# A change to a kernel

A Trainium2 kernel in Tile. Each change is traced through the code before it is run; then its result is given, and at the end why.

## The inputs

From the reference program:

~~~python
D_MODEL = 1024
BATCH = 1
SEQ = 512
DEPTH = 2
F32 = jnp.float32
N_BRANCHES = 4
BRANCH_WIDTH = 512
NORM_EPS = 1e-6
CHUNK = 64
GLA_HEADS = 4
GLA_DK = 64
GLA_DV = BRANCH_WIDTH // GLA_HEADS
GLA_KEY = GLA_HEADS * GLA_DK
GLA_RANK = 16
GLA_GATE_TEMP = 16.0
RET_HEADS = 4
RET_DK = 64
RET_DV = BRANCH_WIDTH // RET_HEADS
RET_KEY = RET_HEADS * RET_DK
ROPE_BASE = 10000.0
LRU_BLOCKS = 8
LRU_BLOCK_DIM = BRANCH_WIDTH // LRU_BLOCKS
CONV_WIDTH = 4
LRU_C = 8.0
S5_GROUP = 16
S5_GROUPS = BRANCH_WIDTH // S5_GROUP
S5_STATE = 64
S5_BLOCK = 128
IN_SIZES = (GLA_KEY, GLA_KEY, BRANCH_WIDTH, GLA_RANK, BRANCH_WIDTH,
            RET_KEY, RET_KEY, BRANCH_WIDTH, BRANCH_WIDTH,
            BRANCH_WIDTH, BRANCH_WIDTH,
            BRANCH_WIDTH, BRANCH_WIDTH)
IN_COLS = sum(IN_SIZES)
kernel_name = 'hybrid_gla_retnet_rglru_s5_gated_merge'
~~~

The reference program's inputs, by name, type and shape:

~~~text
x: float32 [1, 512, 1024]
norm_gain: float32 [2, 1024]
w_in: float32 [2, 1024, 5136]
gla_w_lr: float32 [2, 16, 256]
gla_b_lr: float32 [2, 256]
gla_norm_gain: float32 [2, 512]
ret_norm_gain: float32 [2, 512]
ret_norm_bias: float32 [2, 512]
lru_conv_w: float32 [2, 4, 512]
lru_conv_b: float32 [2, 512]
lru_w_a: float32 [2, 8, 64, 64]
lru_b_a: float32 [2, 512]
lru_w_x: float32 [2, 8, 64, 64]
lru_b_x: float32 [2, 512]
lru_lambda: float32 [2, 512]
s5_a_re: float32 [2, 32, 64]
s5_a_im: float32 [2, 32, 64]
s5_b_re: float32 [2, 32, 64, 16]
s5_b_im: float32 [2, 32, 64, 16]
s5_c_re: float32 [2, 32, 16, 64]
s5_c_im: float32 [2, 32, 16, 64]
s5_d: float32 [2, 512]
s5_log_dt: float32 [2, 32]
s5_glu_w: float32 [2, 512, 512]
s5_glu_b: float32 [2, 512]
w_merge_gate: float32 [2, 4, 1024, 1024]
w_branch: float32 [2, 4, 512, 1024]
w_out: float32 [2, 1024, 1024]
final_norm_gain: float32 [1024]
~~~

## The kernel

This version passes the check below. Parts that the changes do not touch are left out, as marked.

~~~python
from contextlib import ExitStack
from math import factorial as fac
import numpy as np
import concourse.bacc as bacc
import concourse.bass as bass
import concourse.tile as tile
from concourse import mybir
from concourse.bass_utils import run_bass_kernel_spmd
F32 = mybir.dt.float32
F32R = mybir.dt.float32r
I32 = mybir.dt.int32
AF = mybir.ActivationFunctionType
ALU = mybir.AluOpType
ADD, SUB, MUL = ALU.add, ALU.subtract, ALU.mult
AX = mybir.AxisListType
DEPTH, T, D, W = 2, 512, 1024, 512
P, NT, KD, KW = 128, 4, 8, 4
EPS = 1e-6
HEADS, DK, DV = 4, 64, 128
GROUPS = 32
NE = 8
# ... lines 22 to 28 left out
def chunk_plan():
# ... lines 30 to 37 left out
    def w(mat, col0):
        for kq in range(4):
            plan.append(("w", mat, col0, kq))
# ... lines 41 to 46 left out
    def merge(b):
        for m in range(8):
            plan.append(("c", f"g{b}", m * 128))
            if m % 2 == 1:
                plan.append(("b", f"b{b}", (m - 1) * 128))
    win("gv", "t")
    win("gg", "c")
    win("gq", "c")
    win("gk", "c")
    win("su", "c")
# ... lines 57 to 66 left out
    plan.append(("b", "glu", 0))
    plan.append(("b", "glu", 256))
# ... lines 69 to 86 left out
def hybrid_kernel(tc, x, wch, wgv, pcols, wlr, lrubd, s5a, s5bc, s5d, gains, ident_d, smask_d, rmask_d, rope_d,
                  gtab_d, perm_d, out, dbg=None):
    nc = tc.nc
    act, dve, pool, pe, sp = nc.scalar, nc.vector, nc.gpsimd, nc.tensor, nc.sync
    es = ExitStack()
    cp = es.enter_context(tc.tile_pool(name="const", bufs=1))
# ... lines 93 to 97 left out
    dp = es.enter_context(tc.tile_pool(name="dram", bufs=1, space=bass.MemoryType.DRAM))
    es.enter_context(tc.manual_schedule(engines={mybir.EngineType.PE}))
    uid = [0]
    def nm(s):
        uid[0] += 1
        return f"{s}_{uid[0]}"
# ... lines 104 to 107 left out
    def one(tag, shape, dt=F32, bufs=1):
        return sm.tile(list(shape), dt, tag=tag, name=nm(tag), bufs=bufs)
# ... lines 110 to 113 left out
    def pss(shape=(P, 512)):
        return pp.tile(list(shape), F32, tag="ps", name=nm("ps"))
    def const(shape, dt=F32):
        return cp.tile(list(shape), dt, name=nm("c"))
    def dump(name, ap):
        if dbg is not None and name in dbg:
            sp.dma_start(dbg[name], ap)
# ... lines 121 to 126 stand in the diff
        sp.dma_start(t, src[tt * P:(tt + 1) * P, :])
        return t
    def load_gain(i):
        t = big("S4", [P, D])
        sp.dma_start(t, gains[i:i + 1, :].to_broadcast([P, D]))
        return t
    neghalf = const([P, 4])
    dve.memset(neghalf, -0.5)
    ebase = const([P, 36])
    dve.memset(ebase, float(np.float32(np.e)))
    one_col = const([P, 1])
    dve.memset(one_col, 1.0)
    warm = const([P, 1])
    act.activation(warm, one_col, AF.Exp)
    sgn = const([P, 2])
    dve.memset(sgn[:64, 0:1], -1.0)
    dve.memset(sgn[64:, 0:1], 1.0)
    dve.memset(sgn[:64, 1:2], 1.0)
    dve.memset(sgn[64:, 1:2], -1.0)
    gcol = const([P, 2])
    for h in range(HEADS):
        dve.memset(gcol[64 * (h % 2):64 * (h % 2) + 64, h // 2:h // 2 + 1], float(GAMMA[h] ** 64))
# ... lines 149 to 162 stand in the diff
        def add(self, gen, wait=0):
            g = [self.now + wait, gen]
            self.gens.append(g)
            return g
        def _step(self, g):
            try:
                g[0] = self.now + (next(g[1]) or 1)
# ... lines 170 to 184 left out
    queue = [(l, j) for l in range(DEPTH) for j in range(NCH)]
# ... lines 186 to 188 left out
    def emit_raw():
# ... lines 190 to 192 left out
        sp.dma_start(raw, wch[l, j] if j > 1 else wgv[l, j])
        raws[nxt[0]] = raw
        nxt[0] += 1
    def emit_split(i):
        raw = raws.pop(i)
        hi = wp.tile(list(raw.shape), F32R, tag="hi", name=nm("hi"), bufs=WB)
        lo = wp.tile(list(raw.shape), F32R, tag="lo", name=nm("lo"), bufs=WB)
        act.activation(hi, raw, AF.Copy)
# ... lines 201 to 211 left out
    def get_weight(kind, mat):
# ... lines 213 to 218 left out
        return ready.pop((l, j))
    def mm3(ps, parts, per=2):
        n = len(parts)
        for i, (lh, ll, rh, rl) in enumerate(parts):
# ... lines 223 to 227 left out
    def split(dst_h, dst_l, src, scale=None):
        if scale is None:
            act.activation(dst_h, src, AF.Copy)
            dve.tensor_tensor(dst_l, src, dst_h.bitcast(F32), SUB)
        else:
            act.activation(dst_h, src, AF.Copy, scale=scale)
            dve.scalar_tensor_tensor(dst_l, src, scale, dst_h.bitcast(F32), op0=MUL, op1=SUB)
    def rstd_of(ss, n, scale):
        ms = tiny([P, n])
        dve.tensor_scalar(ms, ss, scale, EPS, op0=MUL, op1=ADD)
# ... lines 238 to 255 left out
    def turn_to_u(hg, tt, uh, ul):
        for j in range(2):
# ... lines 258 to 260 left out
            src = ps.rearrange("p (k t) -> p k t", k=4)
# ... lines 262 to 268 left out
    def proj_t(evac, mat="in", n=256, before=None):
# ... lines 270 to 273 left out
        per = 512 // n
        for tp in range(NT // per):
# ... lines 276 to 278 left out
            for j in range(per):
                ts = slice((per * tp + j) * P, (per * tp + j + 1) * P)
# ... lines 281 to 283 left out
    def proj_w(evac, mat, xh, xl, between=None, sets=((0, 1), (2, 3))):
        ws = []
        for tts in sets:
            ps = {}
            for kq in range(4):
                if kq == len(ws):
                    ws.append([w.rearrange("p (k c) -> p k c", k=2) for w in get_weight("w", mat)])
                for tt in tts:
                    ts = slice(tt * P, (tt + 1) * P)
# ... lines 293 to 307 left out
        act.activation(t, ps, AF.Tanh, scale=0.5)
        dve.scalar_tensor_tensor(dst, t, 1.0, ps, op0=ADD, op1=MUL)
    def s5_params(l, pc):
# ... lines 311 to 320 left out
        step, el = ev[:, :32], ev[:, 32:36]
        q = one("q64", [P, 6, 4])
        d, wv, w2, pv, mx = q[:, 0], q[:, 1], q[:, 2], q[:, 3], q[:, 4]
# ... lines 324 to 330 left out
        dve.scalar_tensor_tensor(pv, pv, 1.0, wv, op0=ADD, op1=MUL)
# ... lines 332 to 338 left out
        mag, th, n, r, z, ps_, pc_, sn, cs, abr, abi, t0, den, fre, fim, t1 = (w[:, i] for i in range(16))
# ... lines 340 to 387 left out
        ca = one("s5ca", [P, 2, 5, G])
        va = one("s5va", [P, 2, 4, G])
# ... lines 390 to 400 left out
        for tau in range(4):
            k = 3 - tau
            dve.tensor_copy(va[:, 0, tau], ca[:, 0, k])
            dve.tensor_scalar(va[:, 1, tau], ca[:, 1, k], sgn[:, 0:1], None, op0=MUL)
        dve.tensor_scalar(ca[:, 0], ca[:, 0], sgn[:, 1:2], None, op0=MUL)
        bt = one("s5bt", [P, 2, G, 16])
        at = one("s5at", [P, 2, G, 8])
        c4, sg4 = wx[:, 0], wx[:, 1]
        double(sn, cs, sg4, c4)
        double(sg4, c4, sn, cs)
        dve.tensor_scalar(sg4, sn, sgn[:, 1:2], None, op0=MUL)
        dve.tensor_copy(c4, cs)
        tmp = [one(t, [P, G, 8]) for t in ("sw", "r1", "gt", "cos")]
        def grow(tab, m, c, s):
            b = lambda a: a[:, :, None].to_broadcast([P, G, m])
# ... lines 416 to 422 left out
        for tab, nlev in ((bt, 4), (at, 3)):
            pool.memset(tab[:, 0, :, 0:1], 1.0)
            pool.memset(tab[:, 1, :, 0:1], 0.0)
            for lev in range(nlev):
                grow(tab, 1 << lev, c4, sg4)
                double(sg4, c4, sn, cs)
                dve.tensor_copy(sg4, sn)
                dve.tensor_copy(c4, cs)
        return dict(f=pt, ca=ca, va=va, bt=bt, at=at, spl=spl)
    def s5_scan(l, par, uc, sd, gap):
        st = {}
        def u_of(e):
            return uc[e // 4][:, 2 * (e % 4):2 * (e % 4) + 2]
        def prep(e):
            g0 = 4 * e
            bc = one("bc", [P, 4, 4, 16], bufs=2)
            sp.dma_start(bc, s5bc[l, e])
            Pq, Qq, CP, CQ = (bc[:, i] for i in range(4))
            bb = one("bb", [P, 4, 4, 16])
            def fb(i):
                return par["f"][:, i, g0:g0 + 4, None].to_broadcast([P, 4, 16])
            for dst, a, b, fi in ((0, Pq, Qq, 1), (1, Qq, Pq, 2)):
                pool.tensor_tensor(bb[:, dst], a, fb(0), MUL)
                pool.tensor_tensor(bb[:, 2], b, fb(fi), MUL)
                pool.tensor_tensor(bb[:, dst], bb[:, dst], bb[:, 2], ADD)
            Bb, Bs = bb[:, 0], bb[:, 1]
            va, ca = par["va"], par["ca"]
            x1, x2 = one("x1", [P, 4, 4, 16]), one("x2", [P, 4, 4, 16])
            vc = lambda i: va[:, i, :, g0:g0 + 4].rearrange("p k g -> p g k")[:, :, :, None].to_broadcast([P, 4, 4, 16])
# ... lines 452 to 461 stand in the diff
            pool.tensor_tensor(x1, ce(CP), cc(0), MUL)
            pool.tensor_tensor(x2, ce(CQ), cc(1), MUL)
            pool.tensor_tensor(cazs[e % 3], x1, x2, SUB)
        def angles(e):
            g0 = 4 * e
            cos, sin = one("cos", [P, 4, 8, 16]), one("sin", [P, 4, 8, 16])
            m1 = one("kt", [P, 4, 8, 16])
            ab = lambda i: par["at"][:, i, g0:g0 + 4, :, None].to_broadcast([P, 4, 8, 16])
            bb2 = lambda i: par["bt"][:, i, g0:g0 + 4, None, :].to_broadcast([P, 4, 8, 16])
            pool.tensor_tensor(cos, ab(0), bb2(0), MUL)
            pool.tensor_tensor(m1, ab(1), bb2(1), MUL)
            pool.tensor_tensor(cos, cos, m1, SUB)
            pool.tensor_tensor(sin, ab(0), bb2(1), MUL)
            pool.tensor_tensor(m1, ab(1), bb2(0), MUL)
            pool.tensor_tensor(sin, sin, m1, ADD)
# ... lines 477 to 517 stand in the diff
            gt = one("gt", [P, 4, P])
            for g in range(4):
                dve.tensor_tensor_scan(gt[:, g], par["f"][:, 3, g0 + g:g0 + g + 1].to_broadcast([P, P]), r1[:, g],
                                       0.0, MUL, ADD)
            yield 4
            sw = one("sw", [P, 4, P])
            pin(act.activation(sw[:64], gt[64:], AF.Copy))
            pin(act.activation(sw[64:], gt[:64], AF.Copy))
            hp = one("r1", [P, 4, P])
            dve.tensor_tensor(gt, gt, cos, MUL)
            pool.tensor_tensor(sw, sw, sin, MUL)
# ... lines 529 to 545 stand in the diff
                act.activation(w2, y, AF.Square)
                pool.tensor_scalar(w2, w2, 0.044715, 1.0, op0=MUL, op1=ADD)
                pool.tensor_tensor(w2, w2, y, MUL)
                yield
                act.activation(w2, w2, AF.Tanh, scale=float(np.sqrt(2 / np.pi)))
                dve.scalar_tensor_tensor(y, w2, 1.0, y, op0=ADD, op1=MUL)
        for i in range(NE + 2):
            if i < NE:
                prep(i)
# ... lines 555 to 565 stand in the diff
            if 1 <= i <= NE:
                yield from scan(i - 1)
            yield 2
            next(gelu, None)
    def attention(q, k, kt, v, S, decay, mask, norm, final, gap):
        def scores(t, R):
            for hp in range(2):
                for par in range(2):
                    for c in range(2):
                        cs = slice((2 * t + c) * 64, (2 * t + c) * 64 + 64)
                        pe.matmul(R[par][64 * c:64 * c + 64, hp * 64:hp * 64 + 64], k(64 * par, hp, cs),
# ... lines 577 to 585 stand in the diff
                    for n in ns:
                        r, h = slice(64 * (n % 2), 64 * (n % 2) + 64), 2 * hp + par
                        pe.matmul(R[n % 2][64 * par:64 * par + 64, P + hp * DV:P + hp * DV + DV],
                                  kt[r, n // 2, h * 64:(h + 1) * 64], v[r, n // 2, h * DV:(h + 1) * DV],
                                  start=True, stop=True)
        def update(n, R):
            src = R[n % 2][:, P:3 * P].rearrange("p (a b) -> p a b", a=2)
            if n == 0:
                dve.tensor_copy(S[:, 1], src)
                return
# ... lines 596 to 640 stand in the diff
    uh, ul = big("uh", [P, KD, T], F32R), big("ul", [P, KD, T], F32R)
    ident = const([P, P])
    sp.dma_start(ident, ident_d)
    ht = [load_h(x, 0)]
    gain = load_gain(0)
    emit_raw()
    ht.append(load_h(x, 1))
# ... lines 648 to 650 left out
    for tt in range(NT):
# ... lines 652 to 658 left out
        firsts.append((hg, ss))
# ... lines 660 to 665 left out
    smask = const([P, 64], I32)
    sp.dma_start(smask, smask_d)
    rmask = const([P, 2, 2, 64])
    sp.dma_start(rmask, rmask_d)
    sp.dma_start(perm, perm_d)
    rope = const([P, 2, NT, 64])
    sp.dma_start(rope, rope_d)
    gtab = const([P, 2, HEADS])
    sp.dma_start(gtab, gtab_d)
    def layer_params(l):
        pc = one("pc", [P, NPC], bufs=2)
        sp.dma_start(pc, pcols[l])
        hc = one("hc", [P, 6, 4], bufs=2)
        for i, name in enumerate(("ggain", "rgain", "rbias", "ba", "bx", "gb")):
            pool.tensor_scalar(hc[:, i], pc[:, PC[name][0]:PC[name][0] + 4], 0.5, None, op0=MUL)
        wr = one("kt", [48, 256])
        sp.dma_start(wr, wlr[l])
        wl = one("wlr", [48, 256], F32R)
        act.activation(wl, wr, AF.Copy)
        dve.tensor_tensor(wl[32:], wr[32:], wl[32:].bitcast(F32), SUB)
        sd = one("sd", [P, 16])
        sp.dma_start(sd, s5d[l])
        return pc, hc, wl, sd
    lp = layer_params(0)
    s5p = s5_params(0, lp[0])
    for l in range(DEPTH):
        pc, hc, wlr_sb, sd = lp
        col = lambda name, i: pc[:, PC[name][0] + i:PC[name][0] + i + 1]
        v = big("v8", [P, NT, W])
        lt = one("lt", [P, NT, 48], F32R)
        def evac_gv(tt, ps):
            act.activation(v[:, tt, :256], ps[:, :256], AF.Copy)
            g = ps[:, None, 256:].to_broadcast([P, 2, 16])
            l3 = lt[:, tt].rearrange("p (a r) -> p a r", a=3)
            act.activation(l3[:, 0::2], g, AF.Copy)
# ... lines 701 to 705 left out
        dec = one("dec", [P, 2, 8])
        def gla_decay():
            yield 1
            plr = pss()
            for tt in range(NT):
                pe.transpose(plr[:48, tt * P:(tt + 1) * P], lt[:, tt].bitcast(F32), ident)
            lr = s2([48, T], F32R)
            act.activation(lr, plr[:48], AF.Copy)
            yield 2
            for hp in range(2):
                z = pss()
                pe.matmul(z, wlr_sb[:, hp * P:(hp + 1) * P], lr, start=True, stop=True)
                act.activation(E[:, 1, hp], z, AF.Abs, bias=col("blr", hp))
                dve.tensor_scalar(E[:, 0, hp], z, col("blr", hp), 0.0, op0=ADD, op1=ALU.min)
            act.activation(E[:, 1], E[:, 1], AF.Exp, scale=-1.0)
            act.activation(E[:, 1], E[:, 1], AF.Ln, bias=one_col)
# ... lines 722 to 725 left out
            act.activation(E[:, 0], cum, AF.Exp, scale=1.0 / 16)
            act.activation(E[:, 1], cum, AF.Exp, scale=-1.0 / 16)
            for hp in range(2):
                dve.tensor_copy(dec[:, hp], E[:, 0, hp, 63::64])
                cv = cum[:, hp].rearrange("p (n c) -> p n c", c=64)
                pool.tensor_tensor(kt_[:, hp].rearrange("p (n c) -> p n c", c=64),
                                   cv[:, :, 63:64].to_broadcast([P, 8, 64]), cv, SUB)
            act.activation(kt_, kt_, AF.Exp, scale=1.0 / 16)
        gd = bg.add(gla_decay())
        proj_t(lambda tp, ps: act.activation(v[:, 2 * tp:2 * tp + 2, 256:], ps, AF.Copy))
        sil = big("sil8", [P, 4, T])
        for m in range(4):
            silu2(sil[:, m], proj_c())
        bg.finish(gd)
        for hp in range(2):
            ps = proj_c()
            dve.scalar_tensor_tensor(E[:, 0, hp], ps, DK ** -0.5, E[:, 0, hp], op0=MUL, op1=MUL)
        for hp in range(2):
# ... lines 744 to 747 left out
        S = big("S4", [P, 4, 2, DV])
        def gla_core(E=E, kt_=kt_, v=v, sil=sil, oh=oh, ol=ol, S=S, dec=dec, hc=hc):
            kt = one("kt", [P, NT, 256])
            for t2 in range(2):
                pt = pss([P, 2, 2, P])
                for j in range(2):
                    for hp in range(2):
                        tt = 2 * t2 + j
# ... lines 756 to 763 stand in the diff
                    act.activation(sq[:, par], po[par], AF.Square)
                ss = tiny([P, 2, 2])
                dve.tensor_reduce(ss, sq, axis=AX.X, op=ADD)
                r = rstd_of(ss.rearrange("p a b -> p (a b)"), HEADS, 1.0 / DV).rearrange("p (a b) -> p a b", a=2)
                on = s2([P, 2, 2, DV])
# ... lines 769 to 779 stand in the diff
        gg_ = bg.add(gla_core(), 3)
        uc = [big(f"uc{i}", [P, 8, P]) for i in range(2)]
        for i in range(2):
# ... lines 783 to 792 stand in the diff
            t0 = 4 * (m % 2)
            wbd = one("wbd", [P, 2, P])
            sp.dma_start(wbd, lrubd[l, :, m::4])
            wbh, wbl = one("wbh", [P, 2, P], F32R), one("wbl", [P, 2, P], F32R)
            split(wbh, wbl, wbd)
# ... lines 798 to 800 left out
            act.activation(xc, ps, AF.Identity, scale=cw(3), bias=col("cb", m))
# ... lines 802 to 804 left out
            yield 9
            def gate(i):
                g = psm()
                for n, (a, b) in enumerate(((wbh, xh), (wbh, xl), (wbl, xh))):
# ... lines 809 to 812 left out
            act.activation(tr, pa, AF.Tanh, scale=0.5, bias=hc[:, 3, m:m + 1])
            yield 1
# ... lines 815 to 817 left out
            act.activation(gl, px, AF.Tanh, scale=0.5, bias=hc[:, 4, m:m + 1])
            act.activation(tl, tr, AF.Tanh, scale=spl[:, 0, m:m + 1], bias=spl[:, 0, m:m + 1])
            act.activation(rl, tr, AF.Exp, scale=spl[:, 2, m:m + 1], bias=spl[:, 2, m:m + 1])
# ... lines 821 to 830 left out
            dve.scalar_tensor_tensor(of[:, m], xc, 0.5, of[:, m], op0=MUL, op1=MUL)
        lbs = []
        for m in range(4):
# ... lines 834 to 836 left out
            lbs.append(bg.add(lru_block(m, ps, ofl)))
# ... lines 838 to 840 left out
        s5g = bg.add(s5_scan(l, s5p, uc, sd, 16), 1)
        acc = [None] * KD
        def split_o(of):
            oh, ol = big("oh", [P, KW, T], F32R), big("ol", [P, KW, T], F32R)
            for k in range(KW):
                split(oh[:, k], ol[:, k], of[:, k])
            return oh, ol
        def merge(b, oh, ol, first, finish=None, of=None):
            bw, ts = None, []
            for m in range(KD):
                if m % 2 == 0:
                    for j in range(2):
                        gps = proj_c(f"g{b}")
                        if m == j == 0 and of is not None:
                            oh, ol = split_o(of)
                        ts.append(s2())
                        act.activation(ts[-1], gps, AF.Tanh, scale=0.5)
                    bw = [w.rearrange("p (m k c) -> p m k c", m=2, k=KW) for w in get_weight("b", f"b{b}")]
                t = ts[m]
# ... lines 860 to 871 left out
        krot, qrot = big("c4b", [P, NT, 256]), big("c4a", [P, NT, 256])
        rT = big("e8", [P, 4, T])
        u_hi, u_lo = (lambda k, ts, t=t: t[:, k, ts] for t in (uh, ul))
        def rotate(tt, ps):
            xg = s2([P, 2, HEADS, 64])
            dve.tensor_tensor(xg, ps.rearrange("p (a h d) -> p a h d", a=2, h=HEADS),
                              gtab[:, :, :, None].to_broadcast([P, 2, HEADS, 64]), MUL)
            m1 = s2([P, 2 * HEADS, 2, 32])
# ... lines 880 to 882 left out
            for hf in range(2):
                pool.tensor_tensor(m1[:, :, hf], xv[:, :, 1 - hf],
                                   s[:, hf][:, None, :].to_broadcast([P, 2 * HEADS, 32]), MUL)
            dve.tensor_tensor(xv, xv, c[:, None].to_broadcast([P, 2 * HEADS, 2, 32]), MUL)
            xf = xg.rearrange("p a h d -> p a (h d)")
            mf = m1.rearrange("p (a h) s d -> p a (h s d)", a=2)
            for a, dst in ((1, krot), (0, qrot)):
                dve.tensor_tensor(dst[:, tt], xf[:, a], mf[:, a], ADD)
            def turn():
                yield 14
                pt = pss([P, 4, P])
                for i in range(4):
                    src = (qrot, krot)[i // 2]
                    pe.transpose(pt[:, i], src[:, tt, (i % 2) * P:(i % 2 + 1) * P], ident)
                act.activation(rT[:, :, tt * P:(tt + 1) * P], pt, AF.Copy)
            bg.add(turn())
        proj_w(rotate, "in", u_hi, u_lo)
        rv = big("v8", [P, NT, W])
        proj_w(lambda tt, ps: act.activation(rv[:, tt], ps, AF.Copy), "in", u_hi, u_lo)
        silt = big("sil8", [P, 4, T])
# ... lines 903 to 910 stand in the diff
                    dve.bn_stats(bs[:, h], po[h % 2][:, h // 2])
                    dve.bn_aggr(mv[:, h], bs[:, h])
                r = rstd_of(mv[:, :, 1], HEADS, 1.0)
                on = s2([P, HEADS, DV])
                for h in range(HEADS):
# ... lines 916 to 926 stand in the diff
        rstate = {}
        def start_ret():
            yield 8
            rstate["S"] = big("S4", [P, 4, 2, DV])
            rstate["of"] = big("of8", [P, KW, T])
            yield from ret_core(rstate["S"], rstate["of"])
        dump(f"o_lru{l}", ofl)
        rg = bg.add(start_ret())
        merge(2, None, None, False, of=ofl)
        bg.finish(rg)
        dump(f"o_ret{l}", rstate["of"])
        merge(1, None, None, False, of=rstate["of"])
        sils = [None] * 4
# ... lines 940 to 951 stand in the diff
        for m in range(4):
            split(yh[:, m], yl[:, m], y5n[:, m])
            silu2(of5[:, m], proj_c())
        yhf, ylf = (t.rearrange("p c n t -> p c (n t)") for t in (yh, yl))
        gw = None
        for m in range(4):
# ... lines 958 to 962 left out
            act.activation(t, ps, AF.Tanh, scale=0.25, bias=hc[:, 5, m:m + 1])
# ... lines 964 to 967 left out
        if l < DEPTH - 1:
# ... lines 969 to 971 left out
        def finish(m, t):
            if m % 4 == 0:
                mh.append(big(("v8", "e8")[m // 4], [P, 4, T], F32R))
                ml.append(big(("sil8", "of8")[m // 4], [P, 4, T], F32R))
            dve.tensor_tensor(t, t, acc[m], ADD)
            split(mh[m // 4][:, m % 4], ml[m // 4][:, m % 4], t, scale=0.5)
        mh, ml = [], []
        merge(3, None, None, False, finish, of=of5)
        hsrc = x if l == 0 else h_dram
        ht = [load_h(hsrc, tt) for tt in range(NT)]
        gain = load_gain(l + 1)
        sst = [sum_tile(2) for _ in range(NT)]
        hgs = [hg_tiles(tt) for tt in range(NT)]
        last = l == DEPTH - 1
        if not last:
            uh, ul = big("uh", [P, KD, T], F32R), big("ul", [P, KD, T], F32R)
        for j in range(2):
            cs = slice(j * 512, (j + 1) * 512)
            def evac(tt, ps, j=j, cs=cs):
                dve.tensor_tensor(ht[tt][:, cs], ps, ht[tt][:, cs], ADD)
                sumsq(sst[tt][:, j:j + 1], ht[tt][:, cs])
                (dve if j else pool).tensor_tensor(hgs[tt][j], ht[tt][:, cs], gain[:, cs], MUL)
# ... lines 994 to 996 left out
                if not last:
                    sp.dma_start(h_dram[tt * P:(tt + 1) * P, :], ht[tt])
                    return
                for i in range(2):
                    sp.dma_start(out[tt * P:(tt + 1) * P, i * 512:(i + 1) * 512], hgs[tt][i])
            def between(tt, j=j):
# ... lines 1003 to 1006 left out
            proj_w(evac, "out", lambda k, ts: mh[k // 4][:, k % 4, ts], lambda k, ts: ml[k // 4][:, k % 4, ts], between,
                   sets=((0, 1), (2,), (3,)) if j else ((0, 1), (2, 3)))
        def before(tt, hgs=hgs, uh=uh, ul=ul):
# ... lines 1010 to 1012 left out
def shape_tables():
    i = np.arange(P)
    ident = np.eye(P, dtype=np.float32)
    j, q = i[:, None], i[None, :]
    smask = ((j % 64) <= i[None, :64]).astype(np.int32)
    g = np.array(GAMMA)
    rmask = np.where(((j % 64) <= i[None, :64])[:, None, :], (g ** -64.0)[None, :, None], 0.0)
    rmask = rmask.reshape(P, 2, 2, 64).transpose(0, 2, 1, 3)
    rmask = np.ascontiguousarray(rmask).astype(np.float32)
    half = 32
    inv = (np.float32(10000.0) ** (-np.arange(half, dtype=np.float32) / np.float32(half))).astype(np.float32)
    ang = (np.arange(T, dtype=np.float32)[:, None] * inv[None, :]).astype(np.float32).astype(np.float64)
    c, s = np.cos(ang), np.sin(ang)
# ... lines 1026 to 1033 stand in the diff
    a = {k: np.asarray(v) for k, v in inp.items()}
    wch = np.empty((DEPTH, NCH, P, 1024), np.float32)
    for l in range(DEPTH):
        mats = {"in": a["w_in"][l], "out": a["w_out"][l], "glu": a["s5_glu_w"][l]}
        for b in range(4):
            mats[f"g{b}"] = a["w_merge_gate"][l, b]
            mats[f"b{b}"] = a["w_branch"][l, b]
        for j, e in enumerate(PLAN):
            M = mats[e[1]]
            c0 = e[2]
            if e[0] == "c":
                t = M[:, c0:c0 + 128].reshape(8, P, 128).transpose(1, 0, 2)
            elif e[0] == "w":
                t = M[e[3] * 256:(e[3] + 1) * 256, c0:c0 + 512].reshape(2, P, 512).transpose(1, 0, 2)
            elif e[0] == "t":
                t = M[e[3] * 512:(e[3] + 1) * 512, c0:c0 + 256].reshape(4, P, 256).transpose(1, 0, 2)
            else:
                t = M[:, c0:c0 + 256].reshape(4, P, 2, 128).transpose(1, 2, 0, 3)
            wch[l, j] = t.reshape(P, 1024)
    o, s = OFF["glr"]
    glr = a["w_in"][:, :, o:o + s].reshape(DEPTH, 2, 4, P, 16).transpose(0, 1, 3, 2, 4)
    wgv = np.concatenate([wch[:, :2].reshape(DEPTH, 2, P, 4, 256), glr], 4).reshape(DEPTH, 2, P, 1088)
    wlr = np.concatenate([a["gla_w_lr"]] * 3, 1)
    pc = np.empty((DEPTH, P, NPC), np.float32)
    for name, key in (("blr", "gla_b_lr"), ("ggain", "gla_norm_gain"), ("rgain", "ret_norm_gain"),
# ... lines 1059 to 1061 left out
        pc[:, :, o:o + s] = a[key].reshape(DEPTH, s, P).transpose(0, 2, 1)
    o, s = PC["cw"]
    pc[:, :, o:o + s] = a["lru_conv_w"].reshape(DEPTH, 4, 4, P).transpose(0, 3, 2, 1).reshape(DEPTH, P, 16)
    bd = np.zeros((DEPTH, P, 8, P), np.float32)
    for i, key in enumerate(("lru_w_a", "lru_w_x")):
# ... lines 1067 to 1069 left out
    s5a = np.empty((DEPTH, P, 3, GROUPS), np.float32)
    for h in range(2):
        r = slice(64 * h, 64 * h + 64)
        s5a[:, r, 0] = a["s5_a_re"].transpose(0, 2, 1)
        s5a[:, r, 1] = a["s5_a_im"].transpose(0, 2, 1)
        s5a[:, r, 2] = a["s5_log_dt"][:, None, :]
    br, bi = (a[k].transpose(0, 2, 1, 3) for k in ("s5_b_re", "s5_b_im"))
# ... lines 1077 to 1083 stand in the diff
            "wlr": wlr, "lrubd": bd, "s5a": s5a, "s5bc": s5bc, "s5d": np.ascontiguousarray(s5d), "gains": gains,
            "ident": ident, "smask": smask, "rmask": rmask, "rope": rope, "gtab": gtab, "perm": perm}
def kernel(**inputs):
    ins = layouts(inputs)
    nc = bacc.Bacc("TRN2", target_bir_lowering=False, num_devices=1, dynamic_dma_scratch_size=1024)
    arrays, args = {}, []
    for name, arr in ins.items():
        arrays[f"in_{name}"] = arr
        args.append(nc.dram_tensor(f"in_{name}", arr.shape, mybir.dt.from_np(arr.dtype), kind="ExternalInput").ap())
    args.append(nc.dram_tensor("out_0", (T, D), F32, kind="ExternalOutput").ap())
# ... lines 1094 to 1096 left out
    return np.ascontiguousarray(r.results[0]["out_0"]).reshape(1, T, D)
~~~

## The check

Each version is built for the chip and then run in the instruction-level simulator with its race detector on. The run must end, and the outputs must be finite and agree with the reference within bounds. A version can fail by a data race, a semaphore race, a deadlock, NaN or inf, wrong values, a read of memory that it has not written, or a refusal by the build. The simulator fills memory that was never written with NaN and refuses most reads of bytes that still belong to an earlier tile. Tile gives a tile its slot at its first write; tiles of one tag take their slots in the order in which the code first writes them, while other ready work may be reordered; a deadlock over slots is found when the kernel is built.

## Change 1, to the kernel above

~~~diff
--- before.py
+++ after.py
@@ -121,6 +121,8 @@
     def pin(ins):
         return tc.keep_in_program_order(ins)
     h_dram = dp.tile([T, D], F32, name="h_dram")
+    su_dram = [dp.tile([P, 2, 4, P], F32, name=f"su_dram{i}") for i in range(2)]
+    y_dram = [dp.tile([P, 8, P], F32, name=f"y_dram{i}") for i in range(2)]
     HTAG = ("c4a", "c4b", "uc0", "uc1")
     def load_h(src, tt):
         t = big(HTAG[tt], [P, D])
@@ -149,14 +151,12 @@
     resetm = const([P, 8, 64], mybir.dt.bfloat16)
     pool.memset(resetm, 1.0)
     pool.memset(resetm[:, :, 0:1], 0.0)
-    sczero = const([P, 2, 2, P])
-    vz = const([P, 2, 4, 2, 16])
-    vz3 = const([P, 4, 4, 2, 16])
+    sczero = const([P, 2, 2, 64])
+    pool.memset(sczero, 0.0)
+    vz, vz3 = const([P, 4, 4, 16]), const([P, 4, 4, 16])
     cazs = [const([P, 4, 5, 16]) for _ in range(3)]
-    perm = const([P, P + 2])
-    tzs = [const([P, 2, P]) for _ in range(2)]
-    for t in (sczero, vz3, *tzs):
-        pool.memset(t, 0.0)
+    perm = const([P, 64 + 4])
+    tzs = [const([P, 2, 64]) for _ in range(2)]
     class Bg:
         def __init__(self):
             self.now, self.gens = 0, []
@@ -452,10 +452,9 @@
             ve = lambda t: t[:, :, None, :].to_broadcast([P, 4, 4, 16])
             pool.tensor_tensor(x1, ve(Bb), vc(0), MUL)
             pool.tensor_tensor(x2, ve(Bs), vc(1), MUL)
-            for gg in range(2):
-                pool.tensor_tensor(vz[:, :, :, gg], x1[:, gg::2], x2[:, gg::2], ADD)
-                b3 = lambda t: t[:, gg::2, 3][:, :, None].to_broadcast([P, 2, 4, 16])
-                pool.tensor_tensor(vz3[:, gg::2, :, gg], b3(x1), b3(x2), ADD)
+            pool.tensor_tensor(vz, x1, x2, ADD)
+            b3 = lambda t: t[:, :, 3, None, :].to_broadcast([P, 4, 4, 16])
+            pool.tensor_tensor(vz3, b3(x1), b3(x2), ADD)
             x1, x2 = one("x1", [P, 4, 5, 16]), one("x2", [P, 4, 5, 16])
             cc = lambda i: ca[:, i, :, g0:g0 + 4].rearrange("p k g -> p g k")[:, :, :, None].to_broadcast([P, 4, 5, 16])
             ce = lambda t: t[:, :, None, :].to_broadcast([P, 4, 5, 16])
@@ -477,41 +476,58 @@
             st["cos"] = cos.rearrange("p g a b -> p g (a b)")
             st["sin"] = sin.rearrange("p g a b -> p g (a b)")
         def taps(e):
-            pv = pss([P, 2, P])
+            pv = pss()
+            pk = pv[:, 2 * P:3 * P].rearrange("p (a b) -> p a b", a=2)
+            pv = pv[:, :2 * P].rearrange("p (a b) -> p a b", a=2)
             for pr in range(2):
-                pe.transpose(pv[:, pr], vz[:, pr].rearrange("p a b c -> p (a b c)"), ident)
-            pk = pss([P, 4, 64])
-            for g in range(4):
-                pe.matmul(pk[:, g], vz3[:, g].rearrange("p a b c -> p (a b c)"), cazs[e % 3][:, g, 0:4],
-                          start=True, stop=True)
+                pe.transpose(pv[:, pr], vz[:, 2 * pr:2 * pr + 2].rearrange("p a b c -> p (a b c)"), ident)
             st["taps"] = pv, pk
+        def lags(e):
+            pk = st["taps"][1]
+            for pr in range(2):
+                for gg in range(2):
+                    g = 2 * pr + gg
+                    pe.matmul(pk[64 * gg:64 * gg + 64, pr], vz3[:, g].rearrange("p a b -> p (a b)"),
+                              cazs[e % 3][:, g, 0:4], start=False, stop=True, skip_group_check=True)
         def factors(e):
             pv, pk = st.pop("taps")
-            vt = one("vt", [P, 4, P])
-            for gg in range(2):
-                act.activation(vt[:, gg::2], pv, AF.Copy, scale=perm[:, P + gg:P + gg + 1])
+            vt = one("vt", [P, 2, P])
+            act.activation(vt, pv, AF.Copy)
             st["vt", e] = vt
             tz = tzs[e % 2]
-            tzv = tz.rearrange("p r (g c) -> p (r g) c", g=2)
-            for j in range(4):
-                act.activation(tzv[32 * j:32 * j + 32, :, 16 * j:64], pk[32 * j:32 * j + 32, :, 0:64 - 16 * j],
-                               AF.Copy)
+            step = lambda j: perm[:, 64 + j:65 + j]
+            act.activation(tz, pk, AF.Copy, scale=step(0))
+            for j in range(1, 4):
+                dve.scalar_tensor_tensor(tz[:, :, 16 * j:], pk[:, :, :64 - 16 * j], step(j), tz[:, :, 16 * j:],
+                                         op0=MUL, op1=ADD)
             for pr in range(2):
                 i = 2 * e + pr
-                dve.scalar_tensor_tensor(tz[:, pr], perm[:, :P], sd[:, i:i + 1], tz[:, pr], op0=MUL, op1=ADD)
+                dve.scalar_tensor_tensor(tz[:, pr], perm[:, :64], sd[:, i:i + 1], tz[:, pr], op0=MUL, op1=ADD)
         def states(e):
             u2, vt = u_of(e), st.pop(("vt", e))
-            pst = pss([P, 4, P])
-            for g in range(4):
-                pe.matmul(pst[:, g], vt[:, g], u2[:, g // 2], start=True, stop=True)
-            st["pst"] = pst
+            for pr in range(2):
+                for gg in range(2):
+                    r = slice(64 * gg, 64 * gg + 64)
+                    for c in range(2):
+                        pe.matmul(st["bank"][gg][64 * c:64 * c + 64, pr * P:pr * P + P],
+                                  vt[r, pr, 64 * c:64 * c + 64], u2[r, pr], start=pr == 0, stop=True,
+                                  skip_group_check=True)
+            st["pst"] = [b[:, :2 * P].rearrange("p (a b) -> p a b", a=2) for b in st["bank"]]
+        def direct(e, alone):
+            u2, tz = u_of(e), tzs[e % 2]
+            for pr in range(2):
+                for gg in range(2):
+                    r = slice(64 * gg, 64 * gg + 64)
+                    pe.matmul(st["bank"][gg][r, (2 + pr) * P:(3 + pr) * P], tz[r, pr], u2[r, pr],
+                              start=alone and pr == 0, stop=False, skip_group_check=True)
         def scan(e):
             g0, pst, cos, sin = 4 * e, st.pop("pst"), st["cos"], st["sin"]
             sw = one("sw", [P, 4, P])
-            act.activation(sw[:64], pst[64:], AF.Copy)
-            act.activation(sw[64:], pst[:64], AF.Copy)
             r1 = one("r1", [P, 4, P])
-            dve.tensor_tensor(r1, pst, cos, MUL)
+            for gg in range(2):
+                act.activation(sw[:64, gg::2], pst[gg][64:], AF.Copy)
+                act.activation(sw[64:, gg::2], pst[gg][:64], AF.Copy)
+                dve.tensor_tensor(r1[:, gg::2], pst[gg], cos[:, gg::2], MUL)
             pool.tensor_tensor(sw, sw, sin, MUL)
             dve.tensor_tensor(r1, r1, sw, ADD)
             yield 3
@@ -529,17 +545,18 @@
             dve.memset(hp[:, :, 0:1], 0.0)
             dve.tensor_tensor(hp[:, :, 1:P], gt[:, :, 0:P - 1], sw[:, :, 0:P - 1], SUB)
             st["hp", e] = hp
-        def outputs(e):
-            u2, hp, caz, tz = u_of(e), st.pop(("hp", e)), cazs[e % 3], tzs[e % 2]
-            py = pss([P, 2, P])
-            for pr in range(2):
-                pe.matmul(py[:, pr], tz[:, pr], u2[:, pr], start=pr == 0, stop=False, skip_group_check=True)
+        def outputs(e, bank):
+            u2, hp, caz = u_of(e), st.pop(("hp", e)), cazs[e % 3]
             for pr in range(2):
                 for gg in range(2):
                     g = 2 * pr + gg
-                    pe.matmul(py[64 * gg:64 * gg + 64, pr], caz[:, g, 1:5].rearrange("p a b -> p (a b)"), hp[:, g],
-                              start=False, stop=True, skip_group_check=True)
-            act.activation(u2, py, AF.Copy)
+                    pe.matmul(bank[gg][64 * gg:64 * gg + 64, (2 + pr) * P:(3 + pr) * P],
+                              caz[:, g, 1:5].rearrange("p a b -> p (a b)"), hp[:, g], start=False, stop=True,
+                              skip_group_check=True)
+            yield
+            for gg in range(2):
+                r = slice(64 * gg, 64 * gg + 64)
+                act.activation(u2[r], bank[gg][r, 2 * P:].rearrange("p (a b) -> p a b", a=2), AF.Copy)
             if e % 2 == 1:
                 y = uc[e // 4][:, 4 * (e // 2 % 2):4 * (e // 2 % 2) + 4].rearrange("p a n -> p (a n)")
                 w2 = s2()
@@ -555,11 +572,18 @@
             if 1 <= i <= NE:
                 angles(i - 1)
             yield gap - 8
+            if i < NE:
+                taps(i)
+            if i >= 1:
+                st["bank"] = [pss() for _ in range(2)]
             if 1 <= i <= NE:
                 states(i - 1)
+            if i >= 2:
+                direct(i - 2, i > NE)
+            gelu = outputs(i - 2, st["bank"]) if i >= 2 else iter(())
+            next(gelu, None)
             if i < NE:
-                taps(i)
-            gelu = outputs(i - 2) if i >= 2 else iter(())
+                lags(i)
             next(gelu, None)
             if i < NE:
                 factors(i)
@@ -577,9 +601,7 @@
                                   q(64 * par, hp, cs), start=True, stop=True)
         def masks(R):
             for par in range(2):
-                for c in range(2):
-                    r = slice(64 * c, 64 * c + 64)
-                    mask(sczero[r, par, :, r], R[par][r, :P].rearrange("p (a b) -> p a b", a=2), par, r)
+                mask(sczero[:, par], R[par][:, :P].rearrange("p (a b) -> p a b", a=2), par)
         def kv(ns, R):
             for hp in range(2):
                 for par in range(2):
@@ -596,45 +618,57 @@
             for hp in range(2):
                 dve.scalar_tensor_tensor(S[:, (n + 1) % 4, hp], S[:, n % 4, hp], decay(hp, n), src[:, hp], op0=MUL,
                                          op1=ADD)
-        def values(t):
-            po = []
-            for par in range(2):
-                po.append(pss([P, 2, DV]))
+        def values(t, po, swap):
+            for c in range(2):
+                par = c ^ swap
+                r = slice(64 * c, 64 * c + 64)
                 for hp in range(2):
-                    h = 2 * hp + par
-                    pe.matmul(po[par][:, hp], sczero[:, par, hp], v[:, t, h * DV:(h + 1) * DV], start=hp == 0,
-                              stop=False, skip_group_check=True)
-            return po
+                    h, o = 2 * hp + par, 64 * (c ^ hp)
+                    pe.matmul(po[par][o:o + 64, hp], sczero[r, par, hp], v[r, t, h * DV:(h + 1) * DV],
+                              start=swap == 1, stop=False, skip_group_check=True)
         def inter(t, po):
             for hp in range(2):
                 for par in range(2):
                     for c in range(2):
-                        n = 2 * t + c
+                        n, o = 2 * t + c, 64 * (c ^ hp)
                         if n == 0:
                             continue
-                        pe.matmul(po[par][64 * c:64 * c + 64, hp], q(64 * par, hp, slice(n * 64, n * 64 + 64)),
+                        pe.matmul(po[par][o:o + 64, hp], q(64 * par, hp, slice(n * 64, n * 64 + 64)),
                                   S[64 * par:64 * par + 64, n % 4, hp], start=False, stop=True,
                                   skip_group_check=True)
+        def halves(t, h):
+            for c in range(2):
+                o = 64 * (c ^ (h // 2))
+                yield slice(o, o + 64), slice(t * P + 64 * c, t * P + 64 * c + 64)
+        def turned(on):
+            pT = pss([P, HEADS, P])
+            for h in range(HEADS):
+                pe.transpose(pT[:, h], on(h), ident)
+            return pT
         on = None
         for t in range(-1, NT + 1):
+            between = t == NT - 1
+            if t >= 1 and not between:
+                pT = turned(on)
             if 0 <= t < NT:
-                po = values(t)
-            if t >= 1:
-                pT = pss([P, HEADS, P])
-                for h in range(HEADS):
-                    pe.transpose(pT[:, h], on(h), ident)
-            if 0 <= t < NT:
-                inter(t, po)
+                po = [pss([P, 2, DV]) for _ in range(2)]
+                values(t, po, 1)
+            if between:
+                pT = turned(on)
             ns = [n for n in (2 * t + 1, 2 * t + 2) if 0 <= n < 7]
             if t + 1 < NT:
                 R = [pss() for _ in range(2)]
                 scores(t + 1, R)
                 kv(ns, R)
+            if 0 <= t < NT:
+                values(t, po, 0)
+                inter(t, po)
+            if t + 1 < NT:
                 masks(R)
                 for n in ns:
                     update(n, R)
             if t >= 1:
-                final(t - 1, pT)
+                final(t - 1, pT, halves)
             if 0 <= t < NT:
                 on = norm(po)
             yield gap
@@ -756,8 +790,8 @@
                         pe.transpose(pt[:, j, hp], kt_[:, hp, tt * P:(tt + 1) * P], ident)
                 act.activation(kt[:, 2 * t2:2 * t2 + 2], pt.rearrange("p j a b -> p j (a b)"), AF.Copy)
             yield 3
-            def mask(dst, src, par, r):
-                dve.copy_predicated(dst, smask[r, None, :].to_broadcast([64, 2, 64]), src)
+            def mask(dst, src, par):
+                dve.copy_predicated(dst, smask[:, None, :].to_broadcast([P, 2, 64]), src)
             def norm(po):
                 sq = s2([P, 2, 2, DV])
                 for par in range(2):
@@ -769,11 +803,15 @@
                 for par in range(2):
                     dve.tensor_tensor(on[:, par], po[par], r[:, par, :, None].to_broadcast([P, 2, DV]), MUL)
                 return lambda h: on[:, h % 2, h // 2]
-            def final(t, pT):
+            def final(t, pT, halves):
                 ts = slice(t * P, (t + 1) * P)
                 p = s2([P, HEADS, P])
-                for h in range(HEADS):
+                for h in range(2):
                     dve.scalar_tensor_tensor(p[:, h], pT[:, h], hc[:, 0, h:h + 1], sil[:, h, ts], op0=MUL, op1=MUL)
+                for h in range(2, HEADS):
+                    for i, (cs, hs) in enumerate(halves(t, h)):
+                        dve.scalar_tensor_tensor(p[:, h, 64 * i:64 * i + 64], pT[:, h, cs], hc[:, 0, h:h + 1],
+                                                 sil[:, h, hs], op0=MUL, op1=MUL)
                 split(oh[:, :, ts], ol[:, :, ts], p)
             yield from attention(lambda b, hp, cs: E[b:b + 64, 0, hp, cs], lambda b, hp, cs: E[b:b + 64, 1, hp, cs],
                                  kt, v, S, lambda hp, n: dec[:, hp, n:n + 1], mask, norm, final, 6)
@@ -783,10 +821,11 @@
             su = big("c4a", [P, 2, 4, P])
             for j in range(2):
                 act.activation(su[:, j], proj_c().rearrange("p (n t) -> p t n", t=4), AF.Copy)
+            sp.dma_start(su_dram[i], su)
             uv = uc[i].rearrange("p (c q) n -> p c q n", q=4)
-            for q in range(4):
-                for tau in range(4):
-                    sp.dma_start(uv[32 * tau:32 * tau + 32, :, q, :], su[32 * q:32 * q + 32, :, tau, :])
+            sv = su_dram[i].rearrange("(q g r) c t n -> g t r c q n", g=2, r=16)
+            for j in range(8):
+                sp.dma_start(uv[16 * j:16 * j + 16], sv[j // 4, j % 4])
         ofl = big("of8", [P, KW, T])
         spl = s5p["spl"]
         def lru_block(m, ps, of):
@@ -903,8 +942,8 @@
         for m in range(4):
             silu2(silt[:, m], proj_c())
         def ret_core(S, of):
-            def mask(dst, src, par, r):
-                dve.tensor_tensor(dst, src, rmask[r, par], MUL)
+            def mask(dst, src, par):
+                dve.tensor_tensor(dst, src, rmask[:, par], MUL)
             def norm(po):
                 bs, mv = tiny([P, HEADS, 6]), tiny([P, HEADS, 2])
                 for h in range(HEADS):
@@ -916,11 +955,12 @@
                     dve.tensor_scalar(on[:, h], po[h % 2][:, h // 2], mv[:, h, 0:1], r[:, h:h + 1], op0=SUB,
                                       op1=MUL)
                 return lambda h: on[:, h]
-            def final(t, pT):
+            def final(t, pT, halves):
                 ts = slice(t * P, (t + 1) * P)
                 for h in range(HEADS):
-                    act.activation(of[:, h, ts], pT[:, h], AF.Identity, scale=hc[:, 1, h:h + 1],
-                                   bias=hc[:, 2, h:h + 1])
+                    for d, cs in [(ts, slice(0, P))] if h < 2 else [(hs, cs) for cs, hs in halves(t, h)]:
+                        act.activation(of[:, h, d], pT[:, h, cs], AF.Identity, scale=hc[:, 1, h:h + 1],
+                                       bias=hc[:, 2, h:h + 1])
                 pool.tensor_tensor(of[:, :, ts], of[:, :, ts], silt[:, :, ts], MUL)
             yield from attention(lambda b, hp, cs: rT[b:b + 64, hp, cs], lambda b, hp, cs: rT[b:b + 64, 2 + hp, cs],
                                  krot, rv, S, lambda hp, n: gcol[:, hp:hp + 1], mask, norm, final, 6)
@@ -940,12 +980,10 @@
         bg.finish(s5g)
         y5 = big("v8", [P, 4, 4, P])
         for i in range(2):
-            uv = uc[i].rearrange("p (c q) n -> p c q n", q=4)
-            for q in range(4):
-                for gg in range(2):
-                    for tau in range(4):
-                        r0, r1 = 32 * q + 16 * gg, 64 * gg + 16 * tau
-                        sp.dma_start(y5[r0:r0 + 16, 2 * i:2 * i + 2, tau, :], uv[r1:r1 + 16, :, q, :])
+            sp.dma_start(y_dram[i], uc[i])
+            yv = y_dram[i].rearrange("(g t r) (c q) n -> q g r c t n", g=2, r=16, q=4)
+            for j in range(8):
+                sp.dma_start(y5[16 * j:16 * j + 16, 2 * i:2 * i + 2], yv[j // 2, j % 2])
         y5n = y5.rearrange("p c t n -> p c n t")
         yh, yl = big("e8", [P, 4, P, 4], F32R), big("sil8", [P, 4, P, 4], F32R)
         of5 = big("of8", [P, KW, T])
@@ -1026,8 +1064,8 @@
     rope = np.stack([np.concatenate([c, c], 1), np.concatenate([-s, s], 1)])
     rope = rope.reshape(2, NT, P, 64).transpose(2, 0, 1, 3).astype(np.float32)
     gt = np.stack([g[None, :] ** (i[:, None] % 64 + 1.0), DK ** -0.5 * g[None, :] ** (63.0 - i[:, None] % 64)], 1)
-    perm = np.eye(P, dtype=np.float32).reshape(P, 4, 2, 16).transpose(0, 2, 1, 3).reshape(P, P)
-    perm = np.concatenate([perm, i[:, None] // 16 % 2 == np.arange(2)], 1).astype(np.float32)
+    perm = i[:, None] % 64 == np.arange(64)
+    perm = np.concatenate([perm, i[:, None] // 16 % 4 == np.arange(4)], 1).astype(np.float32)
     return ident, smask, rmask, np.ascontiguousarray(rope), np.ascontiguousarray(gt.astype(np.float32)), \
         np.ascontiguousarray(perm)
 def layouts(inp):
@@ -1077,7 +1115,7 @@
     cr, ci = (a[k].transpose(0, 3, 1, 2) for k in ("s5_c_re", "s5_c_im"))
     full = np.stack([np.concatenate(t, 1) for t in ((br, bi), (bi, br), (cr, ci), (ci, cr))], 2)
     s5bc = np.ascontiguousarray(full.reshape(DEPTH, P, 4, NE, 4, 16).transpose(0, 3, 1, 2, 4, 5))
-    s5d = a["s5_d"].reshape(DEPTH, 16, 1, 32).repeat(4, 2).reshape(DEPTH, 16, P).transpose(0, 2, 1)
+    s5d = a["s5_d"].reshape(DEPTH, 16, 2, 1, 16).repeat(4, 3).reshape(DEPTH, 16, P).transpose(0, 2, 1)
     gains = np.concatenate([a["norm_gain"], a["final_norm_gain"][None]], 0)
     ident, smask, rmask, rope, gtab, perm = shape_tables()
     return {"x": np.ascontiguousarray(a["x"].reshape(T, D)), "wch": wch, "wgv": wgv, "pcols": pc,
~~~

### Trace

1. Hunks in order.
- `su_dram`, `y_dram`: two new pairs of DRAM tiles, 4 KiB per row.
- Constants: `sczero` [P,2,2,64] with its own memset; `vz`, `vz3` [P,4,4,16]; `perm` 68 columns; `tzs` [P,2,64], memset dropped.
- `prep`: whole-tile writes of `vz`, `vz3`.
- `taps`, new `lags`: `pv` and `pk` share one PSUM bank.
- `factors`: `vt` [P,2,P]; `tz` built from `step(j)`.
- `states`, new `direct`, `outputs`: K=64 matmuls into `st["bank"][gg]`.
- `scan`: reads `pst[gg]`.
- Scan loop: new order, `bank` allocated for i >= 1.
- `attention`: `masks`, `values(swap)`, `inter` at offset `o`, `halves`, `turned`, loop order.
- `mask` and `final` in both cores.
- `su` and `y5` shuffles go through DRAM.
- Host: `perm`, `s5d`.

2. Dropped memsets. `vz` and `vz3` are written whole in `prep`. `act.activation(tz, pk, AF.Copy, scale=step(0))` writes all of `tz` before the DVE adds read it. `copy_predicated` leaves masked elements of `sczero` alone, and `pool.memset(sczero, 0.0)` covers them. In layer 1 those elements hold the retention mask's zeros, since `rmask` is 0 where `smask` is 0. Each first read has a writer.

3. Does `lags` add onto stale PSUM? Its matmuls all carry `start=False` into columns 256..383. The two fp32 transposes in `taps` write columns 0..255 on 128 partitions, all four quadrants. The Trainium skill, "PSUM — Partial Sum Buffer", states that a first_mm write clears the bits of the whole bank on the quadrants written, and speaks of packed transposes as carrying that flag. With it, columns 256..383 have clear bits. `lags` writes (pr,gg) = (0,0): partitions 0-63, columns 256-319; (0,1): 64-127, same columns; (1,0), (1,1): columns 320-383. Each region is written once, so each overwrites. The flag that `pe.transpose` emits is not printed.

4. `factors` values. `pk` partition is (gg, a, b) with `vz3` equal over a. `uv` partition 16*j takes `sv[j // 4, j % 4]`, so it is (g, tau, r). `step(j)` is 1 where `p // 16 % 4 == j`, the tau. For j=1, columns 16..63 take `pk` columns 0..47 on tau=1 rows only, where `step(0)` left zero: the old shifted copy. `perm[:, :64]` is 1 at `p % 64`, and `s5d` repeats over tau between g and r. The indices agree. `vt[r, pr]` holds the rows (tau, c) of group `2*pr+gg`, matching `u2[r, pr]`.

5. Bits in `bank[gg]`, trip i=2. `states`: pr=0 runs c=0 (partitions 0-63) and c=1 (64-127) with start=True, columns 0..127. pr=1 writes columns 128..255 onto clear bits. `direct(0, False)` writes partitions r, columns 256..511, bits clear, so it overwrites. `outputs` adds onto the same partitions and columns. Trip i=1 has `states` only. Trip i=9 has no `states`; `direct(7, True)` starts at pr=0 for each gg, clearing the quadrants of r. No start follows an open sum.

6. Row tiles. The same page warns that two row tiles writing one bank and quadrant at once collide, and that two groups cannot both start there. `states` and `direct` send row tile gg to `bank[gg]` only. `outputs` and `lags` are K=128.

7. `values`, swap=1, start=True. c=0, par=1: hp0 to partitions 0-63 columns 0..127, hp1 to 64-127 columns 128..255. c=1, par=0: hp0 to 64-127, hp1 to 0-63. Each start clears its own quadrant pair. Swap=0: c=0, par=0: hp0 at 0-63 columns 0..127, where only columns 128..255 are set, so it overwrites; hp1 likewise at 64-127. c=1, par=1 mirrors this. All four regions of each bank are written before `inter` adds; the n=0 skip leaves them valid.

8. Do two row tiles meet in `po[par]`? Swap=1 uses row tile `par^1`; swap=0 and `inter` use row tile `par`. Both reach the same quadrants. Between them stand `scores` (8 matmuls) and `kv` (4 or 8) for t=0..2, and four full-array transposes for t=3 through `between`. "TensorE: Matmul & The Clock Gate" in the Trainium skill states that matmuls start and end in program order, and that tiles on different row groups overlap. `scores` occupies both row tiles, so each tile has other work between the two writes. No semaphore separates them; what rule the detector applies, the Trainium skill does not say. In `R[1]`, `scores` uses row tile par=1 and `kv` row tile `n % 2`=1, consistent. This stays a possible conflict.

9. Slots of tag "ps". Attention trip t=1 holds `pT`, two `po`, two `R`: five, as before. `po` is released after `norm`, which needs `inter`, which now follows the writes of `R`. So `po` and `R` must be live together, four banks, with `pT` freed by `final` on DVE or ACT. In `gla_core`, `final` is written after `masks` on DVE, which may be reordered. The scan trip holds `pv` plus two banks: three, as before. `pv` is freed by `factors` after `lags`, which follows the bank writes. `bank` is freed in the same trip, before `yield 3`. The pool's `bufs` and the `proj_c` holdings are in lines left out.

10. Generator count. `outputs` gains one `yield`; the loop gains one `next`. The first runs the matmuls, the second the copies and the first gelu half, the last the Tanh. `u2` is overwritten after `direct` has read it, on the same tile, tracked by Tile. `tzs[e % 2]` is read by `direct(i-2)` before `factors(i)` rewrites it.

11. `halves`. For h >= 2, hp=1, chunk c sits at `64*(c^1)`; `pT[:, h, cs]` with that `cs` goes to columns 64*i or `hs`. For h < 2, o = 64c, natural order. The `norm` functions work per partition, so the swap does not disturb them.

12. DRAM shuffles. `sv[g,t]` is [r,c,q,n] = [16,2,4,128]; strides in elements are 1024, 512, 32768, 1. The destination matches in shape. For `y5`, partition 16*j = 32q+16g with `yv[j // 2, j % 2]`, as in the old `r0`. The source strides are r 1024, c 512, t 16384, n 1. Each store precedes its loads on a pool tile, so Tile draws the wait, and also against the rewrite in layer 1. Both sides have four dims; a limit on DMA dims the Trainium skill does not say. SBUF partitions come from dim 0 only.

13. Legality. New DVE ops take one PSUM tensor each (`pk`, `pst[gg]`, `pT`, `R`); SBUF inputs start at partition 0. No GpSimd op touches PSUM. Outputs start at partition 0 or 64, within one bank. SBUF use falls.

14. No certain fault follows from the printed lines. The possible ones rank as: a build refusal of the four-dim DMAs or of `lags` without a start, a bank conflict in `po` (step 8), wrong values if the transposes leave bits set. The riskiest new access is the `start=False` write in `lags`, closed by `pe.transpose(pv[:, pr], ...)` in the same bank ahead of it in PE order. The forecast is a pass.

Verdict before the run: it passes the check (chance of passing: 62 in 100).

### Result

The version failed with a data race.

~~~text
PsumBankConflict: PSUM bank conflict (core 0): PE WRITE(ps_181_1165) and the earlier PE WRITE(ps_181_1165) both use PSUM bank 7, partitions 0-31, and nothing orders them: the earlier instruction is PE instruction #518 and engine PE is only synchronized with PE instructions through #478. PSUM collision: two Tensor Engine matmuls from different row tiles (stationary operands at SBUF partitions 64 and 0, tiling mode 64x64) write the same PSUM bank quadrant (partitions 0-63 and 0-63) without ordering. The PE array runs different row tiles of one tiling mode concurrently; on trn2 this is NRT error 1004 (PSUM_COLLISION) at 4 or more fp32 columns per matmul and silently wrong sums at 1-2 columns.
Prior Instruction I-1170 :  PE Matmult out=[dt.float32@ps_181_1165_set+128:[[256, 64], [1, 128]]] in=[dt.float32@v8_84_432_set+131328:[[2048, 64], [1, 128]], dt.float32@c_8_103_set+16448:[[256, 64], [1, 64]]] start_tensor_calc=True stop_tensor_calc=False tile_size=(64, 64) tile_position=(64, 0) 
Current Instruction I-1189 :  PE Matmult out=[dt.float32@ps_181_1165_set:[[256, 64], [1, 128]]] in=[dt.float32@v8_84_432_set:[[2048, 64], [1, 128]], dt.float32@c_8_103_set:[[256, 64], [1, 64]]] start_tensor_calc=False stop_tensor_calc=False tile_size=(64, 64) tile_position=(0, 0) 
~~~

## Trying a fix

Step 8 found it. I-1170 is `values(t, po, 1)` at t=0 (par 0, c 1, hp 1), row tile 64; I-1189 is the `values(t, po, 0)` write from row tile 0. Semaphore order stops at #478. A read of each bank between the passes supplies it.

~~~diff
--- before.py
+++ after.py
@@ -654,4 +654,7 @@
                 po = [pss([P, 2, DV]) for _ in range(2)]
                 values(t, po, 1)
+                for par in range(2):
+                    r = slice(64 * par, 64 * par + 64)
+                    act.activation(warm[r], po[par][r, 1, 0:1], AF.Copy)
             if between:
                 pT = turned(on)
~~~

Each one-column read follows the last swap=1 write into its bank and touches written partitions, `64 * (c ^ 1)` with c = 1 - par. Tile must then hold the swap=0 pass and `inter` behind ACT, and every later write of `po[par]` uses row tile par. `warm` adds no slot. The build has already succeeded; hidden faults in the later scan, `lags` above all, remain the main risk. Chance of passing: 73 in 100.

The patched version passed the check.

The pass bears out the missing order: each one-column ACT read waits for the swap=1 writes, and Tile holds the swap=0 pass behind it. This cures the fault for every trip; the patched version was not run on a chip. It gives up running ahead from one pass into the other without waiting for ACT. A 128-row product in `values` would be another place to mend it. Whether t=3 needs the read was not tested alone.

## Why change 1 failed

The Trainium skill, "PSUM — Partial Sum Buffer", leaves it to software to synchronize row tiles that write one bank and quadrant; disjoint columns do not help. Before the change `values` contracted over all 128 partitions of zero-padded `sczero`, so `inter` on row tile `par` was the only half-array writer. The page gives error 1004 when such writes overlap; whether these do, with 16 matmuls between, is not settled.

The trace in hindsight. Step 8 found the place but left it as "a possible conflict": "`scores` occupies both row tiles, so each tile has other work between the two writes." It took intervening work for ordering, although it noted "No semaphore separates them" and the page cited in step 6 leaves that synchronization to software. Step 14 then listed a build refusal ahead of this conflict and named `lags` as the riskiest access. The patched version leaves `lags` and the DRAM shuffles as they were and passes.

One count in step 8 is wrong: "`kv` (4 or 8) for t=0..2". `ns` is [1, 2], [3, 4] and [5, 6] on those trips, so `kv` issues 8 matmuls on each; it issues 4 only at t=-1. Step 9's "three, as before" is also wrong: the old scan trip took four PSUM tiles, `pst`, `pv`, `pk` and `py`. Step 1 lists `outputs` among the K=64 matmuls, but its operands span all 128 partitions, as step 6 says. None of these bears on the fault.

To carry over. When a change splits a 128-row matmul into row tiles, list for each PSUM tile the operand start partitions of every matmul that writes each quadrant. Two row tiles of one tiling mode that write one bank and quadrant with no wait or explicit drain between them can collide, and the check refuses them, even with disjoint columns and other tiled matmuls in between.
